# A change to a kernel

A Trainium2 kernel in Tile for eight cores. Each change is traced through the code before it is run; then its result is given, and at the end why.

## The inputs

From the reference program:

~~~python
D_MODEL = 1024
BATCH = 1
SEQ = 1024
DEPTH = 1
CHUNK = 64
POOL_WIDTH = 512
POOL_WINDOWS = (2, 4, 8, 16)
POOL_GROUPS = len(POOL_WINDOWS)
POOL_GROUP_DIM = POOL_WIDTH // POOL_GROUPS
HEAD_DIM = 64
N_Q_HEADS = 8
N_KV_HEADS = 2
GQA_GROUP = N_Q_HEADS // N_KV_HEADS
WINDOW = 128
WINDOW_CHUNKS = WINDOW // CHUNK
ROPE_THETA = 500000.0
ROT_DIM = HEAD_DIM // 4
Q_WIDTH = N_Q_HEADS * HEAD_DIM
KV_WIDTH = N_KV_HEADS * HEAD_DIM
IN_WIDTH = POOL_WIDTH + Q_WIDTH + 2 * KV_WIDTH + 2 * D_MODEL
SPLITS = (POOL_WIDTH,
          POOL_WIDTH + Q_WIDTH,
          POOL_WIDTH + Q_WIDTH + KV_WIDTH,
          POOL_WIDTH + Q_WIDTH + 2 * KV_WIDTH,
          POOL_WIDTH + Q_WIDTH + 2 * KV_WIDTH + D_MODEL)
PEER_HEADS = 8
PEER_QDIM = 256
PEER_HALF = PEER_QDIM // 2
N_KEYS = 128
N_EXPERTS = N_KEYS * N_KEYS
PEER_TOPK = 16
PEER_BLOCK = 128
EPS = 1e-6
kernel_name = "chunk_causal_pool_swa_peer_hybrid"
_drawn_inputs = setup_float32
def setup_float32(seed: int = 0) -> dict:
    key = jax.random.key(0)
    ks = jax.random.split(key, 17)
    f32 = jnp.float32
    n = lambda k, shape: jax.random.normal(k, shape, f32)
    return {
        "x": n(ks[0], (BATCH, SEQ, D_MODEL)),
        "g_mix": 1.0 + 0.02 * n(ks[1], (DEPTH, D_MODEL)),
        "w_in": n(ks[2], (DEPTH, D_MODEL, IN_WIDTH)) * D_MODEL ** -0.5,
        "w_pool_grp": n(ks[3], (DEPTH, POOL_GROUPS, POOL_GROUP_DIM, POOL_GROUP_DIM)) * POOL_GROUP_DIM ** -0.5,
        "pool_scale": 1.0 + 0.02 * n(ks[4], (DEPTH, POOL_WIDTH)),
        "attn_sinks": 0.5 * n(ks[5], (DEPTH, N_Q_HEADS)),
        "w_branch_pool": n(ks[6], (DEPTH, POOL_WIDTH, D_MODEL)) * POOL_WIDTH ** -0.5,
        "w_branch_attn": n(ks[7], (DEPTH, Q_WIDTH, D_MODEL)) * Q_WIDTH ** -0.5,
        "w_out": n(ks[8], (DEPTH, D_MODEL, D_MODEL)) * D_MODEL ** -0.5,
        "g_ffn": 1.0 + 0.02 * n(ks[9], (DEPTH, D_MODEL)),
        "w_peer_q": n(ks[10], (DEPTH, D_MODEL, PEER_HEADS * PEER_QDIM)) * D_MODEL ** -0.5,
        "peer_keys_1": n(ks[11], (DEPTH, N_KEYS, PEER_HALF)) * PEER_HALF ** -0.5,
        "peer_keys_2": n(ks[12], (DEPTH, N_KEYS, PEER_HALF)) * PEER_HALF ** -0.5,
        "expert_down": n(ks[13], (DEPTH, N_EXPERTS, D_MODEL)) * D_MODEL ** -0.5,
        "expert_up": n(ks[14], (DEPTH, N_EXPERTS, D_MODEL)) * PEER_HEADS ** -0.5,
        "g_final": 1.0 + 0.02 * n(ks[15], (D_MODEL,)),
    }
def setup_float32(seed=0):
    import zlib
    import numpy as np
    out = dict(_drawn_inputs(seed))
    spreads = {}
    factors = {'g_mix': 2.83, 'pool_scale': 9.47, 'attn_sinks': 64.0, 'g_final': 23.536, 'g_ffn': 22.391}
    for name, (base, spread) in spreads.items():
        noise = np.random.default_rng([zlib.crc32(name.encode()), seed]).standard_normal(out[name].shape)
        drawn = base * np.exp(spread * noise) if base else spread * noise
        out[name] = __import__('jax').numpy.asarray(drawn.astype(out[name].dtype))
    for name, factor in factors.items():
        out[name] = (out[name] * factor).astype(out[name].dtype)
    return out
def setup_inputs():
    return {k: jnp.asarray(v).astype(jnp.bfloat16) for k, v in setup_float32(0).items()}
~~~

## The kernel

This version passes the check below. Parts that the changes do not touch are left out, as marked.

~~~python
import numpy as np
import ml_dtypes
import concourse.bass as bass
import concourse.tile as tile
from concourse import mybir
BF = mybir.dt.bfloat16
F32 = mybir.dt.float32
I32 = mybir.dt.int32
ACTF = mybir.ActivationFunctionType
ALU = mybir.AluOpType
AX = mybir.AxisListType
CORES = ("core_a", "core_b", "hbm")
GROUPS = [list(range(8))]
CAND = [(0, 1, 16), (1, 2, 8), (2, 3, 5), (3, 4, 4), (4, 5, 3), (5, 8, 2), (8, 16, 1)]
NCAND = sum((a1 - a0) * nb for a0, a1, nb in CAND)
def input_shard_spec():
    return {
        "expert_down": (None, CORES, None),
        "expert_up": (None, CORES, None),
        "w_peer_q": (None, None, CORES),
    }
def _tables():
# ... lines 23 to 46 left out
    sel = np.zeros((128, 2, 32), np.float32)
# ... lines 48 to 59 left out
class _Mem:
    def __init__(self, pool, ranges):
        self.pool = pool
        self.free = [[a * 1024, b * 1024] for a, b in ranges]
    def tile(self, shape, dtype, name, at=None):
        n = int(np.prod(shape[1:])) * (2 if dtype == BF else 4)
        n = (n + 31) // 32 * 32
        if at is None:
            for r in self.free:
                if r[1] - r[0] >= n:
                    off = r[0]
                    r[0] += n
                    break
            else:
                raise ValueError(f"no room for {name}: {n}")
        else:
            off = int(at * 1024)
        return self.pool.tile(shape, dtype, name=name, offset=off)
def kernel(tc, ins, outs):
# ... lines 79 to 91 left out
    sy, ve, sc, pe, gp = nc.sync, nc.vector, nc.scalar, nc.tensor, nc.gpsimd
# ... lines 93 to 98 left out
    with ExitStack() as top:
        cp = top.enter_context(tc.tile_pool(name="const", bufs=1))
        def load(t, src, eng=sy):
            eng.dma_start(out=t, in_=src)
        tps = top.enter_context(tc.tile_pool(name="tps", bufs=2, space=bass.MemoryType.PSUM))
        ps = pps = top.enter_context(tc.tile_pool(name="ps", bufs=3, space=bass.MemoryType.PSUM))
        pb = top.enter_context(tc.tile_pool(name="pb", bufs=3, space=bass.MemoryType.PSUM))
        mp = top.enter_context(tc.tile_pool(name="mem", bufs=1))
        pp = _Mem(mp, [(132, 160)])
        pl = _Mem(mp, [(116, 132), (160, 188)])
        x_own = cp.tile([128, 1024], BF, name="x_own")
        x_win = pp.tile([128, 1024], BF, name="x_win")
        w_qkv = pp.tile([128, 8, 768], BF, name="w_qkv", at=64)
        idb = cp.tile([128, 128], BF, name="idb")
# ... lines 113 to 120 left out
        rope_o = pp.tile([128, 32], F32, name="rope_o")
        rope_w = pp.tile([64, 32], F32, name="rope_w")
        vecs = pp.tile([12, 128], BF, name="vecs")
        load(vecs[0:8], ins["g_mix"][0].rearrange("(k p) -> k p", p=128), gp)
        load(vecs[8:12], ins["pool_scale"][0].rearrange("(k p) -> k p", p=128), gp)
        sk_all = pp.tile([128, 8], BF, name="sk_all")
# ... lines 127 to 129 left out
        maskr = pp.tile([128, 64], BF, name="maskr")
        load(maskr[:], mask_d[bass.ds(pid, 1), :].to_broadcast((128, 64)))
        w_p = pp.tile([128, 8, 512], BF, name="w_p", at=76)
        load(w_p[:], w_in[:, :, 0:512])
        w_gp = pp.tile([128, 8, 1024], BF, name="w_gp", at=32)
        load(w_gp[:], w_in[:, :, 1280:2304])
        w_grp = pl.tile([128, 4, 128], BF, name="w_grp")
        band = pl.tile([128, 4, 128], BF, name="band")
        bandh = pl.tile([64, 4, 128], BF, name="bandh")
# ... lines 139 to 141 left out
        w_ga = pp.tile([128, 8, 1024], BF, name="w_ga", at=48)
        load(w_ga[:], w_in[:, :, 2304:3328])
        w_bp = pp.tile([128, 4, 1024], BF, name="w_bp", at=84)
        load(w_bp[:], ins["w_branch_pool"][0].rearrange("(g d) n -> d g n", g=4))
        w_ba = pp.tile([128, 4, 1024], BF, name="w_ba", at=92)
# ... lines 147 to 149 left out
        w_out = pp.tile([128, 8, 1024], BF, name="w_out", at=100)
# ... lines 151 to 153 left out
        g_ffn = pl.tile([128, 1024], BF, name="g_ffn")
        load(g_ffn[:], ins["g_ffn"][0:1, :].to_broadcast((128, 1024)))
        kb = cp.tile([128, 2, 128], BF, name="kb")
        load(kb[:, 0], ins["peer_keys_1"][0])
        load(kb[:, 1], ins["peer_keys_2"][0])
        wq = pp.tile([128, 8, 256], BF, name="wq", at=0)
        load(wq[:], ins["w_peer_q"][0].rearrange("(k p) n -> p k n", p=128))
        dn = ins["expert_down"][0].rearrange("(e p) d -> p e d", p=128)
        D = [pp.tile([128, 4, 1024], BF, name=f"D{q}", at=32 + 8 * q) for q in range(4)]
        for q in range(2):
            load(D[q][:], dn[:, 4 * q:4 * q + 4])
        cslot = cp.tile([128, NCAND], I32, name="cslot")
        load(cslot[:], cslot_d[:, :])
        sinkt = pp.tile([128, 2, 2, 2], BF, name="sinkt")
# ... lines 168 to 171 left out
        iota_k = cp.tile([128, 128], I32, name="iota_k")
        gp.iota(iota_k[:], pattern=[[1, 128]], base=0, channel_multiplier=0)
        iota_e = cp.tile([128, 128, 16], BF, name="iota_e")
        gp.tensor_copy(iota_e[:], iota_k[:].unsqueeze(2).to_broadcast((128, 128, 16)))
        nhalf = cp.tile([128, 2], F32, name="nhalf")
        gp.memset(nhalf[:], -0.5)
        wu = cp.tile([128, 256], BF, name="wu")
        ve.memset(wu[:], 0.0)
        wu_ps = pb.tile([128, 256], F32, name="wu_ps", tag="pb")
        for _ in range(28):
            pe.matmul(wu_ps[:], lhsT=wu[:, 0:128], rhs=wu[:], start=True, stop=True)
        def rstd(r, ss, p0=0, ss2=None):
            ve.tensor_scalar(out=r, in0=ss, scalar1=1e-6 if ss2 is None else ss2, scalar2=None if ss2 is None else 1e-6,
                             op0=ALU.add, op1=ALU.bypass if ss2 is None else ALU.add)
            gp.tensor_tensor(out=r, in0=r, in1=nhalf[p0:p0 + r.shape[0], 0:r.shape[1]], op=ALU.pow)
        def mean_sq(junk, x, acc):
            sc.activation(junk, x, ACTF.Square, scale=1.0 / 32, accum_out=acc)
        junk = pl.tile([128, 1024], F32, name="junk")
        hT = pp.tile([128, 8, 192], BF, name="hT")
        gT = pp.tile([128, 12], F32, name="gT")
        tpv = tps.tile([128, 8, 128], BF, name="tp", tag="tp")
# ... lines 193 to 195 left out
        tp1 = tps.tile([128, 8, 128], BF, name="tp", tag="tp")
        for k in range(8):
            pe.transpose(tp1[:, k], x_own[:, 128 * k:128 * k + 128], idb[:])
        ve.tensor_tensor(out=hT[:, :, 64:192], in0=tp1[:], in1=gT[:, 0:8].unsqueeze(2).to_broadcast((128, 8, 128)),
                         op=ALU.mult)
        tp2 = tps.tile([128, 8, 128], BF, name="tp", tag="tp")
        for k in range(8):
            pe.transpose(tp2[:, k, 0:64], x_win[0:64, 128 * k:128 * k + 128], idb[0:64, 0:64])
        ve.tensor_tensor(out=hT[:, :, 0:64], in0=tp2[:, :, 0:64],
                         in1=gT[:, 0:8].unsqueeze(2).to_broadcast((128, 8, 64)), op=ALU.mult)
        ssx = pp.tile([128, 2], F32, name="ssx")
        r2 = pp.tile([128, 2], F32, name="r2")
# ... lines 208 to 210 left out
        rh = pp.tile([128, 1], F32, name="rh")
        ve.tensor_scalar(out=rh[:], in0=r2[:, 0:1], scalar1=0.5, scalar2=None, op0=ALU.mult)
        r_o, r_w = r2[:, 0:1], r2[:, 1:2]
        def mm8(ps, lo, hi, w, c0, c1):
            for k in range(8):
                pe.matmul(ps, lhsT=hT[:, k, lo:hi], rhs=w[:, k, c0:c1], start=(k == 0), stop=(k == 7))
        q_ps = pps.tile([128, 512], F32, name="q_ps", tag="ps")
        mm8(q_ps[:], 64, 192, w_qkv, 0, 512)
        kv_ps = pps.tile([128, 512], F32, name="kv_ps", tag="ps")
        mm8(kv_ps[:, 0:256], 64, 192, w_qkv, 512, 768)
        kvw_ps = pps.tile([128, 512], F32, name="kvw_ps", tag="ps")
        mm8(kvw_ps[:, 0:256], 0, 128, w_qkv, 512, 768)
        q_sb = pp.tile([128, 4, 2, 64], BF, name="q_sb")
        k_sb = pp.tile([128, 2, 64], BF, name="k_sb")
        kw_sb = pp.tile([64, 2, 64], BF, name="kw_sb")
        v_own = pp.tile([128, 128], BF, name="v_own")
        v_win = pp.tile([128, 128], BF, name="v_win")
        def rope(ps, nh, n, tab, r, tag):
            a = pl.tile([n, nh, 16], F32, name="ra_" + tag)
            b = pl.tile([n, nh, 16], F32, name="rb_" + tag)
            bc = lambda lo, hi: tab[:, lo:hi].unsqueeze(1).to_broadcast((n, nh, hi - lo))
            for o, i, lo, hi in ((a[:], ps[:, :, 0:16], 0, 16), (b[:, :, 0:8], ps[:, :, 8:16], 16, 24),
                                 (b[:, :, 8:16], ps[:, :, 0:8], 24, 32)):
                ve.scalar_tensor_tensor(out=o, in0=i, scalar=r, in1=bc(lo, hi), op0=ALU.mult, op1=ALU.mult)
            return a, b
# ... lines 236 to 245 left out
        ve.tensor_tensor(out=k_sb[:, :, 0:16], in0=a[:], in1=b[:], op=ALU.add)
        sc.mul(kw_sb[:, :, 16:64], kvw[:, :, 16:64], r_w[0:64])
        a, b = rope(kvw, 2, 64, rope_w[:], r_w[0:64], "kw")
        ve.tensor_tensor(out=kw_sb[:, :, 0:16], in0=a[:], in1=b[:], op=ALU.add)
        sc.mul(v_own[:], kv_ps[:, 128:256], r_o)
        sc.mul(v_win[:], kvw_ps[:, 128:256], r_w)
        qT = pp.tile([128, 2, 4, 64], BF, name="qT")
        kT = pp.tile([128, 192], BF, name="kT")
        tp3 = tps.tile([128, 8, 128], BF, name="tp", tag="tp")
# ... lines 255 to 261 left out
        exps = pp.tile([128, 8, 128], BF, name="exps")
        mx = pp.tile([128, 8], F32, name="mx")
        negm = pp.tile([128, 8], F32, name="negm")
        rs = pp.tile([128, 8], F32, name="rs")
        es = pp.tile([128, 8], F32, name="es")
        rinv = pp.tile([128, 8], F32, name="rinv")
        PT = pp.tile([128, 8, 128], BF, name="PT")
# ... lines 269 to 271 left out
        for g in range(2):
            h4 = slice(4 * g, 4 * g + 4)
            s_ps = pb.tile([128, 2, 2, 128], F32, name="s_ps", tag="pb")
# ... lines 275 to 282 left out
            ve.scalar_tensor_tensor(out=mx[:, h4], in0=mx[:, h4], scalar=0.125, in1=sk8[:, h4], op0=ALU.mult, op1=ALU.max)
            ve.tensor_scalar(out=negm[:, h4], in0=mx[:, h4], scalar1=-1.0, scalar2=None, op0=ALU.mult)
            for bk in range(4 * g, 4 * g + 4):
                sc.activation(exps[:, bk], s_ps[:, bk // 2 % 2, bk % 2], ACTF.Exp, bias=negm[:, bk:bk + 1],
                              scale=0.125, accum_out=rs[:, bk:bk + 1])
            ve.tensor_tensor(out=es[:, h4], in0=sk8[:, h4], in1=mx[:, h4], op=ALU.subtract)
            sc.activation(es[:, h4], es[:, h4], ACTF.Exp)
            ve.tensor_tensor(out=rs[:, h4], in0=rs[:, h4], in1=es[:, h4], op=ALU.add)
            ve.reciprocal(rinv[:, h4], rs[:, h4])
            ve.tensor_tensor(out=exps[:, h4], in0=exps[:, h4], in1=rinv[:, h4].unsqueeze(2).to_broadcast((128, 4, 128)),
                             op=ALU.mult)
        pw_ps = pps.tile([128, 512], F32, name="pw_ps", tag="ps")
        mm8(pw_ps[0:64], 0, 64, w_p, 0, 512)
        p_ps = pps.tile([128, 512], F32, name="p_ps", tag="ps")
        mm8(p_ps[:], 64, 192, w_p, 0, 512)
        p_hi = pp.tile([128, 512], BF, name="p_hi")
        p_lo = pp.tile([128, 512], BF, name="p_lo")
        pw_hi = pp.tile([64, 512], BF, name="pw_hi")
        pw_lo = pp.tile([64, 512], BF, name="pw_lo")
        sc.mul(p_hi[:], p_ps[:], r_o)
        ve.scalar_tensor_tensor(out=p_lo[:], in0=p_ps[:], scalar=r_o, in1=p_hi[:], op0=ALU.mult, op1=ALU.subtract)
        sc.mul(pw_hi[:], pw_ps[0:64], r_w[0:64])
        ve.scalar_tensor_tensor(out=pw_lo[:], in0=pw_ps[0:64], scalar=r_w[0:64], in1=pw_hi[:], op0=ALU.mult,
                                op1=ALU.subtract)
        pl_ps = pb.tile([128, 4, 128], F32, name="pl_ps", tag="pb")
        for g in range(4):
            cs = slice(128 * g, 128 * g + 128)
            pe.matmul(pl_ps[:, g], lhsT=p_hi[:, cs], rhs=band[:, g], start=True, stop=False)
            pe.matmul(pl_ps[:, g], lhsT=p_lo[:, cs], rhs=band[:, g], start=False, stop=False)
            pe.matmul(pl_ps[:, g], lhsT=pw_hi[:, cs], rhs=bandh[:, g], start=False, stop=False)
            pe.matmul(pl_ps[:, g], lhsT=pw_lo[:, cs], rhs=bandh[:, g], start=False, stop=True)
        pl_hi = pp.tile([128, 4, 128], BF, name="pl_hi")
        pl_lo = pp.tile([128, 4, 128], BF, name="pl_lo")
        sc.copy(pl_hi[:], pl_ps[:])
        ve.tensor_tensor(out=pl_lo[:], in0=pl_ps[:], in1=pl_hi[:], op=ALU.subtract)
        yg_ps = pb.tile([128, 4, 128], F32, name="yg_ps", tag="pb")
        for g in range(4):
            pe.matmul(yg_ps[:, g], lhsT=w_grp[:, g], rhs=pl_hi[:, g], start=True, stop=False)
            pe.matmul(yg_ps[:, g], lhsT=w_grp[:, g], rhs=pl_lo[:, g], start=False, stop=True)
        yg = pp.tile([128, 4, 128], F32, name="yg")
        yg_hi = pp.tile([128, 4, 128], BF, name="yg_hi")
        yg_lo = pp.tile([128, 4, 128], BF, name="yg_lo")
        ve.tensor_tensor(out=yg[:], in0=yg_ps[:], in1=psc.unsqueeze(2).to_broadcast((128, 4, 128)), op=ALU.mult)
        sc.copy(yg_hi[:], yg[:])
        ve.tensor_tensor(out=yg_lo[:], in0=yg[:], in1=yg_hi[:], op=ALU.subtract)
        tp4 = tps.tile([128, 8, 128], BF, name="tp", tag="tp")
        for bk in range(8):
            pe.transpose(tp4[:, bk], exps[:, bk], idb[:])
        ve.tensor_copy(PT[:], tp4[:])
        a_ps = pb.tile([128, 4, 128], F32, name="a_ps", tag="pb")
        for c in range(2):
            v = v_win if c == 0 else v_own
            for g in range(2):
                for jp in range(2):
                    pe.matmul(a_ps[64 * g:64 * g + 64, 2 * jp:2 * jp + 2, 64 * c:64 * c + 64],
                              lhsT=v[:, 64 * g:64 * g + 64], rhs=PT[:, 4 * g + 2 * c + jp],
                              start=True, stop=True)
        aT = pp.tile([128, 4, 128], BF, name="aT")
        ve.tensor_copy(aT[:], a_ps[:])
        th = {}
        for nm, w in (("gp", w_gp), ("ga", w_ga)):
            for hf in range(2):
                g_ps = pps.tile([128, 512], F32, name="g_ps", tag="ps")
                mm8(g_ps[:], 64, 192, w, 512 * hf, 512 * hf + 512)
                th[nm, hf] = pl.tile([128, 512], F32, name=f"th_{nm}{hf}")
                sc.activation(th[nm, hf][:], g_ps[:], ACTF.Tanh, scale=rh[:])
        m_sb = pl.tile([128, 1024], BF, name="m_sb")
        mT = pl.tile([128, 8, 128], BF, name="mT")
        for hf in range(2):
            cs = slice(512 * hf, 512 * hf + 512)
            yp_ps = pb.tile([128, 512], F32, name="yp_ps", tag="pb")
            for g in range(4):
                pe.matmul(yp_ps[:], lhsT=yg_hi[:, g], rhs=w_bp[:, g, cs], start=(g == 0), stop=False)
                pe.matmul(yp_ps[:], lhsT=yg_lo[:, g], rhs=w_bp[:, g, cs], start=False, stop=(g == 3))
            ya_ps = pb.tile([128, 512], F32, name="ya_ps", tag="pb")
            for g in range(4):
                pe.matmul(ya_ps[:], lhsT=aT[:, g], rhs=w_ba[:, g, cs], start=(g == 0), stop=(g == 3))
            t0, t1 = th["gp", hf], th["ga", hf]
            ve.scalar_tensor_tensor(out=t1[:], in0=t1[:], scalar=1.0, in1=ya_ps[:], op0=ALU.add, op1=ALU.mult)
            ve.scalar_tensor_tensor(out=t0[:], in0=t0[:], scalar=1.0, in1=yp_ps[:], op0=ALU.add, op1=ALU.mult)
            ve.tensor_tensor(out=m_sb[:, cs], in0=t0[:], in1=t1[:], op=ALU.add)
            tp5 = tps.tile([128, 8, 128], BF, name="tp", tag="tp")
            for k in range(4 * hf, 4 * hf + 4):
                pe.transpose(tp5[:, k], m_sb[:, 128 * k:128 * k + 128], idb[:])
            sc.copy(mT[:, 4 * hf:4 * hf + 4], tp5[:, 4 * hf:4 * hf + 4])
        x1 = cp.tile([128, 1024], F32, name="x1")
        ssf = pl.tile([128, 2], F32, name="ssf")
        r_f = cp.tile([128, 1], F32, name="r_f")
        o_pss = [pps.tile([128, 512], F32, name="o_ps", tag="ps") for _ in range(2)]
# ... lines 372 to 376 left out
        hf32 = pl.tile([128, 1024], F32, name="hf32")
        hb = pl.tile([128, 1024], BF, name="hb")
        h_T = cp.tile([128, 8, 128], BF, name="h_T")
        for hf in range(2):
            cs = slice(512 * hf, 512 * hf + 512)
            ve.scalar_tensor_tensor(out=x1[:, cs], in0=o_pss[hf][:], scalar=0.5, in1=x_own[:, cs], op0=ALU.mult, op1=ALU.add)
            mean_sq(junk[:, cs], x1[:, cs], ssf[:, hf:hf + 1])
            (gp, ve)[hf].tensor_tensor(out=hf32[:, cs], in0=x1[:, cs], in1=g_ffn[:, cs], op=ALU.mult)
        rstd(r_f[:], ssf[:, 0:1], 0, ssf[:, 1:2])
        ve.tensor_scalar(out=hb[:, 0:512], in0=hf32[:, 0:512], scalar1=r_f[:], scalar2=None, op0=ALU.mult)
        sc.mul(hb[:, 512:1024], hf32[:, 512:1024], r_f[:])
        for hf in range(2):
            tp6 = tps.tile([128, 8, 128], BF, name="tp", tag="tp")
            for k in range(4):
                kk = 4 * hf + k
                pe.transpose(tp6[:, k], hb[:, 128 * kk:128 * kk + 128], idb[:])
            (ve.tensor_copy, sc.copy)[hf](h_T[:, 4 * hf:4 * hf + 4], tp6[:, 0:4])
        ep = _Mem(mp, [(184, 189)])
        hA = ep.tile([128, 8, 8, 128], BF, name="hA", at=64)
        GrP = [ep.tile([128, 2, 8, 16, 16], BF, name=f"GrP{g}", at=(80, 88, 132, 140)[g]) for g in range(4)]
        Gr = [GrP[j // 2][:, j % 2] for j in range(8)]
        Yr = [ep.tile([128, 1024], BF, name=f"Yr{j}", at=96 + 2 * j if j < 2 else 144 + 2 * j) for j in range(8)]
        Or = hA[:].rearrange("p r k t -> p r (k t)")
        up_src = ins["expert_up"][0].rearrange("(e p) d -> p e d", p=128)
        cc = top.enter_context(tc.collective(
            replica_groups=GROUPS, sems=27,
            shared_outs=[hA[:]] + [t[:] for t in GrP] + [t[:] for t in Yr]))
        sh, sx, sg, sY, sO = cc.sems[0:4], cc.sems[4], cc.sems[5:13], cc.sems[13:22], cc.sems[22:27]
        for qk in range(4):
            kh = slice(2 * qk, 2 * qk + 2)
            cc.remote_dma_broadcast_einops(hA[:, :, kh], h_T[:, kh], remote_sem=sh[qk], repeat="R p k t -> S p R k t")
        for q in (2, 3):
            gp.tensor_copy(D[q][0:1, 0, 0:8], h_T[0:1, 0, 0:8])
            load(D[q][:], dn[:, 4 * q:4 * q + 4])
        g_fin = cp.tile([128, 1024], BF, name="g_fin")
        sel = cp.tile([128, 2, 32], BF, name="sel")
        load(g_fin[:], ins["g_final"][:].unsqueeze(0).to_broadcast((128, 1024)))
        load(sel[:], sel_d[:, :, :])
        kT2 = ep.tile([128, 2, 128], BF, name="kT2")
        tpk = tps.tile([128, 8, 128], BF, name="tp", tag="tp")
        for i in range(2):
            pe.transpose(tpk[:, i], kb[:, i], idb[:])
        ve.tensor_copy(kT2[:], tpk[:, 0:2])
        PEO = mybir.EngineType.PE
        acts = [ep.tile([128, 4, 8, 128], BF, name=f"act{q}", at=100 + 8 * q) for q in range(4)]
        dTs = {}
        top.enter_context(tc.manual_schedule(engines={PEO}))
        def down_t(e):
            tpd = tps.tile([128, 8, 128], BF, name="tp", tag="tp")
            for k in range(8):
                pe.transpose(tpd[:, k], D[e // 4][:, e % 4, 128 * k:128 * k + 128], idb[:])
            dTs[e] = ep.tile([128, 8, 128], BF, name=f"dT{e}", at=108 + 2 * e if e < 4 else 16 + 2 * (e % 6) if e % 6 < 4 else 172 + 2 * (e % 6))
            (sc.copy if e > 7 or e % 2 else ve.tensor_copy)(dTs[e][:], tpd[:])
        aps = {}
        def down_mm(e, hf, ks=range(8)):
            if ks[0] == 0:
                aps[0] = ps.tile([128, 4, 128], F32, name="ac_ps", tag="ps")
            for k in ks:
                pe.matmul(aps[0][:], lhsT=dTs[e][:, k], rhs=hA[:, 4 * hf:4 * hf + 4, k], start=(k == 0), stop=(k == 7))
            if ks[-1] == 7:
                sc.activation(acts[e // 4][:, e % 4, 4 * hf:4 * hf + 4], aps[0][:], ACTF.Gelu_apprx_tanh)
        AB = {}
        def onehot(j):
            tt = slice(16 * j, 16 * j + 16)
            A = ep.tile([128, 128, 16], BF, name=f"A{j}", at=(160, 24)[j % 2])
            B = ep.tile([128, 128, 16], BF, name=f"B{j}", at=(164, 28)[j % 2])
            bc = lambda i: slots[:, i, tt].unsqueeze(1).to_broadcast((128, 128, 16))
            ve.tensor_tensor(out=B[:], in0=iota_e[:], in1=bc(1), op=ALU.is_equal)
            ve.tensor_tensor(out=A[:], in0=iota_e[:], in1=bc(0), op=ALU.is_equal)
            ve.tensor_tensor(out=A[:], in0=A[:], in1=bc(2), op=ALU.mult)
            AB[j] = A, B, ep.tile([128, 128, 16], BF, name=f"Gs{j}", at=168 + 4 * (j % 2))
        def gmat(j, q):
            A, B, Gs = AB[j]
            g_ps = pb.tile([128, 4, 128], F32, name="gg_ps", tag="pb")
            for t in range(4):
                pe.matmul(g_ps[:, t], lhsT=B[:, :, 4 * q + t], rhs=A[:, :, 4 * q + t], start=True, stop=True)
            (sc.copy if q % 2 else ve.tensor_copy)(Gs[:, :, 4 * q:4 * q + 4].rearrange("p i t -> p t i"), g_ps[:])
            if q == 3:
                cc.remote_dma_broadcast_einops(Gr[j], Gs[:], remote_sem=sg[j], rearrange="R p (S i) t -> S p R i t",
                                               sizes={"i": 16})
        for e in range(8):
            down_t(e)
        sp = ep.tile([128, 16, 128], F32, name="sp", at=124)
        qh = ep.tile([128, 2, 1024], BF, name="qh", at=116)
        ql = ep.tile([128, 2, 1024], BF, name="ql", at=120)
        q_pss = [(ps, pb)[i % 2].tile([128, 512], F32, name="pq_ps", tag=("ps", "pb")[i % 2]) for i in range(4)]
        for kh in range(4):
            cc.wait_inc(sh[kh], 16, acquire=[hA[:, :, 2 * kh:2 * kh + 2]])
            for th_ in range(2):
                for f in range(2):
# ... lines 467 to 469 left out
        for th_ in range(2):
            for f in range(2):
                cs = slice(512 * th_, 512 * th_ + 512)
                sc.copy(qh[:, f, cs], q_pss[2 * th_ + f][:])
                ve.tensor_tensor(out=ql[:, f, cs], in0=q_pss[2 * th_ + f][:], in1=qh[:, f, cs], op=ALU.subtract)
        v16 = ep.tile([128, 16, 16], F32, name="v16")
        def scores(t2):
            s_ps = pb.tile([128, 4, 128], F32, name="ps_ps", tag="pb")
            for i in range(4):
                tk, f = 2 * t2 + i // 2, i % 2
                ts_ = slice(128 * tk, 128 * tk + 128)
                pe.matmul(s_ps[:, i], lhsT=qh[:, f, ts_], rhs=kT2[:, f], start=True, stop=False)
                pe.matmul(s_ps[:, i], lhsT=ql[:, f, ts_], rhs=kT2[:, f], start=False, stop=True)
            for i in range(4):
                ve.scalar_tensor_tensor(
# ... lines 485 to 491 left out
        def select():
            ii = ep.tile([128, 16, 16], I32, name="ii", at=4)
            ve.tensor_scalar(out=ii[:], in0=v16[:].bitcast(I32), scalar1=127, scalar2=None, op0=ALU.bitwise_and)
            i16x = ep.tile([128, 2, 16, 8, 16], BF, name="i16x", at=116)
            iv = ii[:].rearrange("p (h f) a -> p f a h", f=2)
            for f in range(2):
                gp.tensor_copy(i16x[:, f], iv[:, f].unsqueeze(3).to_broadcast((128, 16, 8, 16)))
            cand = ep.tile([128, 8, NCAND], F32, name="cand", at=5)
            vv = v16[:].rearrange("p (h f) a -> p f h a", f=2)
            k0 = 0
            for a0, a1, nb in CAND:
# ... lines 503 to 505 left out
                i1 = vv[:, 1, :, 0:nb].unsqueeze(2).to_broadcast((128, 8, na, nb))
                ve.tensor_tensor(out=o, in0=i0, in1=i1, op=ALU.add)
                k0 += na * nb
            ve.scalar_tensor_tensor(
                out=cand[:].bitcast(I32), in0=cand[:].bitcast(I32), scalar=-256,
                in1=cslot[:].unsqueeze(1).to_broadcast((128, 8, NCAND)), op0=ALU.bitwise_and, op1=ALU.bitwise_or)
            t16 = ep.tile([128, 8, 16], F32, name="t16")
            for h in range(8):
                ve.max(out=t16[:, h, 0:8], in_=cand[:, h])
                ve.match_replace(out=cand[:, h], in_to_replace=t16[:, h, 0:8], in_values=cand[:, h], imm_value=-3e38)
                ve.max(out=t16[:, h, 8:16], in_=cand[:, h])
            gt = ep.tile([128, 8, 16], F32, name="gt", at=7.5)
            ve.tensor_tensor(out=gt[:], in0=t16[:], in1=t16[:, :, 0:1].to_broadcast((128, 8, 16)), op=ALU.subtract)
            sc.activation(gt[:], gt[:], ACTF.Exp)
            ab_i = ep.tile([128, 2, 128], I32, name="ab_i", at=6.625)
            ab = ep.tile([128, 2, 128], BF, name="ab")
            tf = t16[:].rearrange("p h k -> p (h k)").bitcast(I32)
            ve.tensor_scalar(out=ab_i[:, 0], in0=tf, scalar1=4, scalar2=15, op0=ALU.logical_shift_right, op1=ALU.bitwise_and)
            ve.tensor_scalar(out=ab_i[:, 1], in0=tf, scalar1=15, scalar2=None, op0=ALU.bitwise_and)
            ve.tensor_copy(ab[:], ab_i[:])
            iota_a = ep.tile([128, 16, 128], BF, name="iota_a", at=176)
            gp.tensor_copy(iota_a[:], iota_k[:, 0:16].unsqueeze(2).to_broadcast((128, 16, 128)))
            eq = res["eq"] = ep.tile([128, 2, 16, 128], BF, name="eq", at=160)
            for f in range(2):
                ve.tensor_tensor(out=eq[:, f], in0=ab[:, f].unsqueeze(1).to_broadcast((128, 16, 128)),
                                 in1=iota_a[:], op=ALU.is_equal)
            ve.tensor_tensor(out=eq[:], in0=eq[:], in1=i16x[:].rearrange("p f a h k -> p f a (h k)"), op=ALU.mult)
            for n in (8, 4, 2, 1):
                ve.tensor_tensor(out=eq[:, :, 0:n], in0=eq[:, :, 0:n], in1=eq[:, :, n:2 * n], op=ALU.add)
            gs = ep.tile([128, 8], F32, name="gs")
            gb = res["gb"] = ep.tile([128, 128], BF, name="gb")
            ve.tensor_reduce(out=gs[:], in_=gt[:], op=ALU.add, axis=AX.X)
            ve.reciprocal(gs[:], gs[:])
            ve.tensor_tensor(out=gb[:].rearrange("p (h k) -> p h k", k=16), in0=gt[:],
                             in1=gs[:].unsqueeze(2).to_broadcast((128, 8, 16)), op=ALU.mult)
        scores(0)
        scores(1)
        up = [ep.tile([128, 4, 1024], BF, name=f"up{q}", at=8 * q) for q in range(2)]
        def load_up(q):
            load(up[q][:], up_src[:, 4 * q:4 * q + 4])
        load_up(1)
        for e in range(16):
            j = e - 7
            for hf in range(2):
                for kk in range(2):
                    down_mm(e, hf, range(4 * kk, 4 * kk + 4))
                    if 0 <= j < 8:
                        gmat(j, 2 * hf + kk)
                    if hf == 0 and kk == 1:
                        if 4 <= e < 12:
                            down_t(e + 4)
                if e == 0:
# ... lines 558 to 560 left out
            if e == 5:
                eq, gb = res["eq"], res["gb"]
                tps1 = tps.tile([128, 8, 128], BF, name="tp", tag="tp")
                pe.transpose(tps1[:, 0], eq[:, 0, 0], idb[:])
                pe.transpose(tps1[:, 1], eq[:, 1, 0], idb[:])
                pe.transpose(tps1[:, 2], gb[:], idb[:])
                mine = ep.tile([128, 3, 128], BF, name="mine")
                ve.tensor_copy(mine[:], tps1[:, 0:3])
                slots = Yr[7][:, 0:384].rearrange("p (i t) -> p i t", i=3)
                cc.remote_dma_broadcast_einops(Yr[7][:, 0:384], mine[:].rearrange("p i t -> p (i t)"), remote_sem=sx,
                                               rearrange="R (S a) n -> S (R a) n", sizes={"a": 16})
                cc.wait_inc(sx, 16, acquire=[Yr[7][:, 0:384]])
                load_up(0)
                onehot(0)
                onehot(1)
            if 0 <= j < 6:
                onehot(j + 2)
            if e == 11:
                up.append(ep.tile([128, 4, 1024], BF, name="up2", at=48))
                load_up(2)
        up.append(ep.tile([128, 4, 1024], BF, name="up3", at=24))
        load_up(3)
        Wt, Yt = {}, {}
        def weight(j):
            cc.wait_inc(sg[j], 16, acquire=[Gr[j]])
            W = Wt[j] = ep.tile([128, 16, 8, 16], BF, name=f"W{j}", at=32 + 4 * (j % 2))
            for q in range(4):
                es_ = slice(4 * q, 4 * q + 4)
                ve.tensor_tensor(out=W[:, es_], in0=acts[q][:, :, :, 16 * j:16 * j + 16],
                                 in1=Gr[j][:, :, es_].rearrange("p r i t -> p i r t"), op=ALU.mult)
        def up_mm(j, hf, es=range(16)):
            if hf == 0:
                Yt[j] = ep.tile([128, 1024], BF, name=f"Y{j}", at=40 + 2 * (j % 2))
            cs = slice(512 * hf, 512 * hf + 512)
            if es[0] == 0:
                yps[0] = ps.tile([128, 512], F32, name="y_ps", tag="ps")
            for e in es:
                pe.matmul(yps[0][:], lhsT=Wt[j][:, e].rearrange("p r t -> p (r t)"), rhs=up[e // 4][:, e % 4, cs],
                          start=(e == 0), stop=(e == 15))
            if es[-1] != 15:
                return
            if j == 7 and hf == 1:
                sc.copy(Yt[j][:, 512:768], yps[0][:, 0:256])
                ve.tensor_copy(Yt[j][:, 768:1024], yps[0][:, 256:512])
            else:
                sc.copy(Yt[j][:, cs], yps[0][:])
            if j == 7 and hf == 0:
                xh, xl = ep.tile([128, 1024], BF, name="xh", at=160), ep.tile([128, 1024], BF, name="xl", at=162)
                sc.copy(xh[:], x1[:])
                gp.tensor_tensor(out=xl[:], in0=x1[:], in1=xh[:], op=ALU.subtract)
                fin["x"] = xh, xl
            if j == 7:
                cc.remote_dma_broadcast_einops(Yr[j][:, cs], Yt[j][:, cs], remote_sem=sY[7 + hf],
                                               rearrange="R (S a) n -> S (R a) n", sizes={"a": 16})
            elif hf == 1:
                cc.remote_dma_broadcast_einops(Yr[j][:], Yt[j][:], remote_sem=sY[j], rearrange="R (S a) n -> S (R a) n",
                                               sizes={"a": 16})
        yps, fin = [None], {}
        def finish(g, js):
            rows = slice(32 * g, 32 * g + 32)
            key = js[-1]
            xo = ep.tile([128, 1024], F32, name=f"xo{key}", at=44 if key != 7 else 164)
            ob = ep.tile([128, 1024], BF, name=f"ob{key}", at=176 + 2 * (key // 2 % 2) if key != 7 else 168)
            ss = cp.tile([128, 3], F32, name="ss", tag="ss")
            fin[key] = xo, ob, ss
            f_pss = []
            for hf in range(2):
                cs = slice(512 * hf, 512 * hf + 512)
                f_ps = pb.tile([128, 512], F32, name="fi_ps", tag="pb")
                f_pss.append(f_ps)
                if key == 7:
                    for i in range(2):
                        pe.matmul(f_ps[rows], lhsT=idb[:, rows], rhs=fin["x"][i][:, cs], start=(i == 0), stop=False)
            for hf in range(2):
                cs = slice(512 * hf, 512 * hf + 512)
                f_ps = f_pss[hf]
                for jj in js:
                    if jj == 7:
                        cc.wait_inc(sY[jj + hf], 16, acquire=[Yr[jj][:, cs]])
                    elif hf == 0:
                        cc.wait_inc(sY[jj], 16, acquire=[Yr[jj][:]])
                    pe.matmul(f_ps[rows], lhsT=sel[:, jj % 2], rhs=Yr[jj][:, cs], start=(jj == js[0] and jj != 7),
                              stop=(jj == js[-1]))
                if key == 7:
                    src = f_ps[rows]
                else:
                    ve.tensor_tensor(out=xo[rows, cs], in0=f_ps[rows], in1=x1[rows, cs], op=ALU.add)
                    src = xo[rows, cs]
                mean_sq(ob[rows, cs], src, ss[rows, hf:hf + 1])
                ve.tensor_tensor(out=xo[rows, cs], in0=src, in1=g_fin[rows, cs], op=ALU.mult)
        def scale(g, js):
            rows = slice(32 * g, 32 * g + 32)
            key = js[-1]
            xo, ob, ss = fin[key]
            rstd(ss[rows, 2:3], ss[rows, 0:1], 32 * g, ss[rows, 1:2])
            ve.tensor_scalar(out=ob[rows, 0:512], in0=xo[rows, 0:512], scalar1=ss[rows, 2:3], scalar2=None, op0=ALU.mult)
            sc.mul(ob[rows, 512:1024], xo[rows, 512:1024], ss[rows, 2:3])
            ar = slice(16 * js[0], 16 * js[-1] + 16)
            cc.remote_dma_broadcast_einops(Or[ar], ob[ar], remote_sem=sO[(1, 3, 5, 6, 7).index(key)],
                                           repeat="R p n -> S p R n")
        out_v = out[:, :].rearrange("(r a) n -> a r n", r=8)
        def store(js):
            ar = slice(16 * js[0], 16 * js[-1] + 16)
            cc.wait_inc(sO[(1, 3, 5, 6, 7).index(js[-1])], 16, acquire=[Or[ar]])
            load(out_v[ar], Or[ar])
        top.enter_context(tc.manual_schedule(engines={PEO, mybir.EngineType.DVE}))
        weight(0)
        for j in range(8):
            if j < 7:
                weight(j + 1)
            up_mm(j, 0)
            if j >= 2 and j % 2 == 0:
                finish(j // 2 - 1, (j - 2, j - 1))
                scale(j // 2 - 1, (j - 2, j - 1))
            if j == 7:
                finish(3, (6,))
            up_mm(j, 1)
            if j >= 3 and j % 2 == 1:
                store((j - 3, j - 2))
        scale(3, (6,))
        store((6,))
        finish(3, (7,))
        scale(3, (7,))
        store((7,))
~~~

## The check

Each version is built for the chip and then run in the instruction-level simulator with its race detector on. The run must end, and the outputs must be finite and agree with the reference within bounds. A version can fail by a data race, a semaphore race, a deadlock, NaN or inf, wrong values, a read of memory that it has not written, or a refusal by the build. The simulator fills memory that was never written with NaN and refuses most reads of bytes that still belong to an earlier tile. Tile gives a tile its slot at its first write; tiles of one tag take their slots in the order in which the code first writes them, while other ready work may be reordered; a deadlock over slots is found when the kernel is built. The race detector takes semaphore waits and drains, with what follows from them, as order. Queue order serves between TensorE's matmuls and transposes, except in the row-tile case below; on another engine it does not order a compute instruction's write after an earlier compute instruction's read, whatever the distance. It also counts as data races, when nothing orders them, two engines on one PSUM bank and 32-partition quadrant, reads included; two matmuls from different row tiles of one tiling mode into one bank and quadrant; and two Pool instructions in which different Q7 cores both read or both write the same 16 partitions, the cores being counted from each operand's start partition. A wait on an engine's compute instruction covers its earlier compute instructions. Most reads of SBUF or PSUM bytes last written under another tensor's name are refused, padding included.

## Change 1, to the kernel above

~~~diff
--- before.py
+++ after.py
@@ -420,13 +420,14 @@
         PEO = mybir.EngineType.PE
         acts = [ep.tile([128, 4, 8, 128], BF, name=f"act{q}", at=100 + 8 * q) for q in range(4)]
         dTs = {}
-        top.enter_context(tc.manual_schedule(engines={PEO}))
+        top.enter_context(tc.manual_schedule(engines={PEO, mybir.EngineType.DVE}))
         def down_t(e):
-            tpd = tps.tile([128, 8, 128], BF, name="tp", tag="tp")
+            pool, tag = (tps, "tp") if e > 7 or e % 2 == 0 else (pb, "pb")
+            tpd = pool.tile([128, 8, 128], BF, name="tp", tag=tag)
             for k in range(8):
                 pe.transpose(tpd[:, k], D[e // 4][:, e % 4, 128 * k:128 * k + 128], idb[:])
             dTs[e] = ep.tile([128, 8, 128], BF, name=f"dT{e}", at=108 + 2 * e if e < 4 else 16 + 2 * (e % 6) if e % 6 < 4 else 172 + 2 * (e % 6))
-            (sc.copy if e > 7 or e % 2 else ve.tensor_copy)(dTs[e][:], tpd[:])
+            (sc.copy if e > 7 or e % 3 == 1 else ve.tensor_copy)(dTs[e][:], tpd[:])
         aps = {}
         def down_mm(e, hf, ks=range(8)):
             if ks[0] == 0:
@@ -436,15 +437,18 @@
             if ks[-1] == 7:
                 sc.activation(acts[e // 4][:, e % 4, 4 * hf:4 * hf + 4], aps[0][:], ACTF.Gelu_apprx_tanh)
         AB = {}
-        def onehot(j):
+        def onehot(j, step):
             tt = slice(16 * j, 16 * j + 16)
-            A = ep.tile([128, 128, 16], BF, name=f"A{j}", at=(160, 24)[j % 2])
-            B = ep.tile([128, 128, 16], BF, name=f"B{j}", at=(164, 28)[j % 2])
             bc = lambda i: slots[:, i, tt].unsqueeze(1).to_broadcast((128, 128, 16))
-            ve.tensor_tensor(out=B[:], in0=iota_e[:], in1=bc(1), op=ALU.is_equal)
-            ve.tensor_tensor(out=A[:], in0=iota_e[:], in1=bc(0), op=ALU.is_equal)
-            ve.tensor_tensor(out=A[:], in0=A[:], in1=bc(2), op=ALU.mult)
-            AB[j] = A, B, ep.tile([128, 128, 16], BF, name=f"Gs{j}", at=168 + 4 * (j % 2))
+            if step == 0:
+                AB[j] = [ep.tile([128, 128, 16], BF, name=f"{n}{j}", at=a[j % 2])
+                         for n, a in (("A", (160, 24)), ("B", (164, 28)), ("Gs", (168, 172)))]
+            A, B, _ = AB[j]
+            if step == 0:
+                ve.tensor_tensor(out=A[:], in0=iota_e[:], in1=bc(0), op=ALU.is_equal)
+                gp.tensor_tensor(out=A[:], in0=A[:], in1=bc(2), op=ALU.mult)
+            else:
+                ve.tensor_tensor(out=B[:], in0=iota_e[:], in1=bc(1), op=ALU.is_equal)
         def gmat(j, q):
             A, B, Gs = AB[j]
             g_ps = pb.tile([128, 4, 128], F32, name="gg_ps", tag="pb")
@@ -551,6 +555,8 @@
                     down_mm(e, hf, range(4 * kk, 4 * kk + 4))
                     if 0 <= j < 8:
                         gmat(j, 2 * hf + kk)
+                    if 0 <= j < 7 and kk == 0:
+                        onehot(j + 1, hf)
                     if hf == 0 and kk == 1:
                         if 4 <= e < 12:
                             down_t(e + 4)
@@ -571,10 +577,8 @@
                                                rearrange="R (S a) n -> S (R a) n", sizes={"a": 16})
                 cc.wait_inc(sx, 16, acquire=[Yr[7][:, 0:384]])
                 load_up(0)
-                onehot(0)
-                onehot(1)
-            if 0 <= j < 6:
-                onehot(j + 2)
+                onehot(0, 0)
+                onehot(0, 1)
             if e == 11:
                 up.append(ep.tile([128, 4, 1024], BF, name="up2", at=48))
                 load_up(2)
@@ -599,11 +603,7 @@
                           start=(e == 0), stop=(e == 15))
             if es[-1] != 15:
                 return
-            if j == 7 and hf == 1:
-                sc.copy(Yt[j][:, 512:768], yps[0][:, 0:256])
-                ve.tensor_copy(Yt[j][:, 768:1024], yps[0][:, 256:512])
-            else:
-                sc.copy(Yt[j][:, cs], yps[0][:])
+            sc.copy(Yt[j][:, cs], yps[0][:])
             if j == 7 and hf == 0:
                 xh, xl = ep.tile([128, 1024], BF, name="xh", at=160), ep.tile([128, 1024], BF, name="xl", at=162)
                 sc.copy(xh[:], x1[:])
@@ -619,42 +619,61 @@
         def finish(g, js):
             rows = slice(32 * g, 32 * g + 32)
             key = js[-1]
-            xo = ep.tile([128, 1024], F32, name=f"xo{key}", at=44 if key != 7 else 164)
-            ob = ep.tile([128, 1024], BF, name=f"ob{key}", at=176 + 2 * (key // 2 % 2) if key != 7 else 168)
-            ss = cp.tile([128, 3], F32, name="ss", tag="ss")
-            fin[key] = xo, ob, ss
+            xo = ep.tile([128, 1024], F32, name=f"xo{key}", at=44)
+            xg = ep.tile([128, 1024], F32, name=f"xg{key}", at=164)
+            ob = ep.tile([128, 1024], BF, name=f"ob{key}", at=176 + 2 * (key % 4 // 2) if key != 7 else 168)
+            ss = cp.tile([128, 3], F32, name="ss", tag="ss", bufs=2)
+            fin[key] = xg, ob, ss
             f_pss = []
             for hf in range(2):
                 cs = slice(512 * hf, 512 * hf + 512)
-                f_ps = pb.tile([128, 512], F32, name="fi_ps", tag="pb")
-                f_pss.append(f_ps)
-                if key == 7:
-                    for i in range(2):
-                        pe.matmul(f_ps[rows], lhsT=idb[:, rows], rhs=fin["x"][i][:, cs], start=(i == 0), stop=False)
+                f_pss.append(pb.tile([128, 512], F32, name="fi_ps", tag="pb"))
+                for jj in js:
+                    if hf == 0:
+                        cc.wait_inc(sY[jj], 16, acquire=[Yr[jj][:]])
+                    pe.matmul(f_pss[hf][rows], lhsT=sel[:, jj % 2], rhs=Yr[jj][:, cs], start=(jj == js[0]),
+                              stop=(jj == js[-1]))
+                ve.tensor_tensor(out=xo[rows, cs], in0=f_pss[hf][rows], in1=x1[rows, cs], op=ALU.add)
             for hf in range(2):
                 cs = slice(512 * hf, 512 * hf + 512)
-                f_ps = f_pss[hf]
-                for jj in js:
-                    if jj == 7:
-                        cc.wait_inc(sY[jj + hf], 16, acquire=[Yr[jj][:, cs]])
-                    elif hf == 0:
-                        cc.wait_inc(sY[jj], 16, acquire=[Yr[jj][:]])
-                    pe.matmul(f_ps[rows], lhsT=sel[:, jj % 2], rhs=Yr[jj][:, cs], start=(jj == js[0] and jj != 7),
-                              stop=(jj == js[-1]))
-                if key == 7:
-                    src = f_ps[rows]
-                else:
-                    ve.tensor_tensor(out=xo[rows, cs], in0=f_ps[rows], in1=x1[rows, cs], op=ALU.add)
-                    src = xo[rows, cs]
-                mean_sq(ob[rows, cs], src, ss[rows, hf:hf + 1])
-                ve.tensor_tensor(out=xo[rows, cs], in0=src, in1=g_fin[rows, cs], op=ALU.mult)
+                mean_sq(ob[rows, cs], xo[rows, cs], ss[rows, hf:hf + 1])
+                ve.tensor_tensor(out=xg[rows, cs], in0=xo[rows, cs], in1=g_fin[rows, cs], op=ALU.mult)
+        def finish7():
+            rows = slice(96, 128)
+            xg = ep.tile([128, 1024], F32, name="xg7", at=168)
+            ob = ep.tile([128, 1024], BF, name="ob7", at=172)
+            ss = cp.tile([128, 3], F32, name="ss7")
+            ss4 = cp.tile([128, 3], F32, name="ss74")
+            fin[7] = xg, ob, ss
+            parts = [(0, 512), (512, 768), (768, 1024)]
+            f_pss = []
+            for i, (c0, c1) in enumerate(parts):
+                f_ps = (pb if i else ps).tile([128, 512], F32, name="fi_ps", tag="pb" if i else "ps")
+                f_pss.append(f_ps)
+                for n in range(2):
+                    pe.matmul(f_ps[rows, 0:c1 - c0], lhsT=idb[:, rows], rhs=fin["x"][n][:, c0:c1], start=(n == 0), stop=False)
+            for i, (c0, c1) in enumerate(parts):
+                if i < 2:
+                    cc.wait_inc(sY[7 + i], 16, acquire=[Yr[7][:, 512 * i:512 * i + 512]])
+                f = f_pss[i][rows, 0:c1 - c0]
+                pe.matmul(f, lhsT=sel[:, 1], rhs=Yr[7][:, c0:c1], start=False, stop=True)
+            for i in (0, 2, 1):
+                c0, c1 = parts[i]
+                f = f_pss[i][rows, 0:c1 - c0]
+                if i < 2:
+                    mean_sq(ob[rows, c0:c1], f, ss4[rows, i:i + 1])
+                ve.tensor_tensor(out=xg[rows, c0:c1], in0=f, in1=g_fin[rows, c0:c1], op=ALU.mult)
+                if i == 2:
+                    mean_sq(ob[rows, c0:c1], f, ss4[rows, i:i + 1])
+            ve.tensor_tensor(out=ss[rows, 0:1], in0=ss4[rows, 0:1], in1=ss4[rows, 1:2], op=ALU.add)
+            fin["ss2"] = ss4[rows, 2:3]
         def scale(g, js):
             rows = slice(32 * g, 32 * g + 32)
             key = js[-1]
-            xo, ob, ss = fin[key]
-            rstd(ss[rows, 2:3], ss[rows, 0:1], 32 * g, ss[rows, 1:2])
-            ve.tensor_scalar(out=ob[rows, 0:512], in0=xo[rows, 0:512], scalar1=ss[rows, 2:3], scalar2=None, op0=ALU.mult)
-            sc.mul(ob[rows, 512:1024], xo[rows, 512:1024], ss[rows, 2:3])
+            xg, ob, ss = fin[key]
+            rstd(ss[rows, 2:3], ss[rows, 0:1], 32 * g, ss[rows, 1:2] if key != 7 else fin["ss2"])
+            ve.tensor_scalar(out=ob[rows, 0:576], in0=xg[rows, 0:576], scalar1=ss[rows, 2:3], scalar2=None, op0=ALU.mult)
+            sc.mul(ob[rows, 576:1024], xg[rows, 576:1024], ss[rows, 2:3])
             ar = slice(16 * js[0], 16 * js[-1] + 16)
             cc.remote_dma_broadcast_einops(Or[ar], ob[ar], remote_sem=sO[(1, 3, 5, 6, 7).index(key)],
                                            repeat="R p n -> S p R n")
@@ -663,7 +682,6 @@
             ar = slice(16 * js[0], 16 * js[-1] + 16)
             cc.wait_inc(sO[(1, 3, 5, 6, 7).index(js[-1])], 16, acquire=[Or[ar]])
             load(out_v[ar], Or[ar])
-        top.enter_context(tc.manual_schedule(engines={PEO, mybir.EngineType.DVE}))
         weight(0)
         for j in range(8):
             if j < 7:
@@ -674,11 +692,11 @@
                 scale(j // 2 - 1, (j - 2, j - 1))
             if j == 7:
                 finish(3, (6,))
+                scale(3, (6,))
             up_mm(j, 1)
             if j >= 3 and j % 2 == 1:
                 store((j - 3, j - 2))
-        scale(3, (6,))
         store((6,))
-        finish(3, (7,))
+        finish7()
         scale(3, (7,))
         store((7,))
~~~

### Trace

1. The diff, hunk by hunk.
 - `manual_schedule` gains DVE from the expert phase on.
 - `down_t`: odd e below 8 uses `pb`/"pb" instead of `tps`/"tp"; the copy engine goes by `e % 3`.
 - `onehot(j, step)`: A in step 0, its multiply on `gp`; B in step 1; same offsets.
 - Loop: `onehot(j + 1, hf)` after `gmat` for j 0 to 6; only `onehot(0, ·)` at e == 5.
 - `up_mm`: one ACT copy for the last half.
 - `finish`: `xo` at 44, new `xg` at 164, `ss` with `bufs=2`.
 - `finish7`: three PSUM tiles, `xg7` at 168, `ob7` at 172, `ss7`, `ss74`.
 - `scale`: split at 576, `fin["ss2"]`.
 - The later `manual_schedule` goes; `scale(3,(6,))` moves before `up_mm(7,1)`.

2. DVE order. Does program order make DVE wait for something that only later DVE work enables? The start is copies for e = 0, 2, 3, 5, 6, then `ql`, scores and `select`. Each reads earlier PE, ACT or Pool results. At e == 5 comes `mine`, then `onehot(0)`, which needs `cc.wait_inc(sx, 16, ...)`. Every core's `mine` precedes its own wait, so no ring of cores forms. From e = 7 the sequence is gmat(j,0) copy, A of j+1, gmat(j,2) copy, B of j+1. No printed line points backwards. The scores and select bodies and the e == 0 calls are partly left out, so their inner order is not judged.

3. PSUM slots in `down_t`. `tpd` is 8·128·2 = 2048 bytes, one bank, equal to the other "pb" tiles; the pools hold 2+3+3 = 8 banks. The "pb" order is e = 1, 3, 5, 7, then two of `q_pss`, then scores. Tile e=7 reuses the slot of e=1, released by an ACT copy; the first q tile takes the slot of e=3, released by a DVE copy issued before `ql`. Both releases come ahead of the PE write that needs them, and no slot cycle appears. Each `dTs[e]` is still copied whole, under its own name.

4. One-hot trips.
 - At e=5, A0 is 160–164 and B0 164–168 KiB, over `eq` (8 KiB at 160), whose transposes precede.
 - At e=7, gmat(0) reads A0/B0 while A1 (24) and B1 (28) are written. dT tiles there end at 16+2·3+2 = 24, and `up1` ends at 16, so nothing overlaps.
 - At e=8, A2 takes A0's bytes. A0's last reader is gmat(0,3) at e=7, earlier on PE, and Tile releases on it. B2 is alike.
 - At e=13, j=6 writes A7/B7; gmat(7) reads them at e=14. `load_up(3)` over 24–32 follows the loop.
 All eight indices are produced, each before its reader.

5. The Pool multiply. `gp.tensor_tensor(out=A[:], in0=A[:], in1=bc(2), op=ALU.mult)` is bf16 in SBUF with no PSUM operand; the Trainium skill's GPSIMD page lists the elementwise operation as slower, not illegal. Does the DVE compare precede it, and PE follow it? Both are tracked accesses to tile A, so Tile puts semaphores on them. All operands start at partition 0, so each Q7 core stays in its own 16 partitions, and successive A tiles use different bytes.

6. Could a peer overwrite `slots` in Yr[7] while Pool or DVE still reads it at e=13? A peer's send into Yr[7] follows its `up_mm(7, 0)`, which needs `weight(7)` and `sg[7]` from this core as well. That increment follows gmat(7), which follows the A7 multiply and B7 compare, the final slot readers. The chain closes the remote race.

7. `finish` for keys 1, 3, 5, 6. Bytes: `xo` 44–48 (Y ends at 44, up2 starts at 48); `xg` 164–168 (B6's last reader is gmat(6) at e=13; `xl` ends at 164). `ob`: key%4//2 gives 0, 1, 0, 1, hence 176, 178, 176, 178. For key 1 PE writes half 0, DVE adds, PE writes half 1, DVE adds, then ACT squares and DVE writes all of `xg`. `xg3` needs `scale(0)` finished, which precedes it on DVE and has an ACT part with no dependence on later work. `ss` alternates over two slots: its accumulators fill columns 0 and 1 before `rstd` reads them, and column 2 is written there.

8. Space in `cp`. Printed tiles: 2048+256+512+224+512+4096+32+512+4096+32+2048+2048+128 = 16544, plus `ss` at 2·32 and two new 32s = 16672 bytes. With 189·1024 = 193536 this is 210208, against about 208 KiB. Left-out tiles are not counted, but the growth is only 96 bytes; about 2,600 remain on printed lines.

9. `finish7`. Parts are (0,512), (512,768), (768,1024), covering 1024 columns. Part 0 takes a "ps" bank, parts 1 and 2 two "pb" banks, so the accumulation groups sit in three distinct banks. In each, the identity matmul of `xh` has start=True, `xl` adds, and `sel[:, 1]` adds last; 7 % 2 = 1 agrees. The PSUM page of the Trainium skill says a first matmul clears the whole bank on its quadrant; one group per bank makes that harmless. Waits: i=0 takes sY[7] for columns 0–511, i=1 takes sY[8] for 512–1023; part 2 lies within the latter and follows it on PE.

10. Is the square sum whole and ordered? ss4 columns 0, 1, 2 get one part each; ss col 0 = ss4 0 + 1, and `rstd` adds `fin["ss2"]` = column 2 and 1e-6. All are written on rows 96–127 before use. ACT squares and DVE products read the same PSUM banks; Tile serializes same-bank pairs, so no collision. `xg7` at 168–172 and `ob7` at 172–174 succeed Gs6 and Gs7; Tile waits for their release. Slots: key 6 used two "pb" tiles, both freed by its DVE adds, ahead of `finish7`.

11. Moved `scale(3,(6,))`. It writes Or[96:112] with sO index 3, read by `store((6,))` after its wait; Or aliases hA. A peer reaches it after sY[6] from every core, hence after this core's expert matmuls have read hA. `up_mm(7, 1)` uses no DVE now, so no DVE instruction of it waits on the move. In `scale`, 0–576 and 576–1024 tile the row exactly. The single ACT copy of Yt[7] still precedes its send.

12. Weighing. No fault survives the trace. The riskiest new access is the Pool multiply reading slots in Yr[7], closed by the chain through `cc.wait_inc(sg[j], 16, ...)`. Next are the `bufs=2` argument on `cp.tile` and the hidden DVE order inside scores and select, where a build refusal or deadlock would come first. A pass is the likelier forecast.

Verdict before the run: it passes the check (chance of passing: 79 in 100).

### Result

The version deadlocked.

~~~text
concourse.bass_interp.DeadlockException: Deadlock detected!
Tile up2_1422 (needed by I-1423, InstDMACopy from kernel.py::102) is waiting for a slot of tag 'offset=49152 bytes=8192 bufs=1 align_bytes=32' of pool 'mem' (bufs=1); all of that tag's slots are held by D2_165.
Tile ab_i_924 (needed by I-926, InstTensorScalarPtr from kernel.py::527) is waiting for a slot of tag 'offset=6784 bytes=1024 bufs=1 align_bytes=32' of pool 'mem' (bufs=1); live tiles on the bytes of that tag's free slots: gt_921.
If the tiles on a line above must be live at the same time, raise bufs= for their tag or give some of them another tag.
If tiles on the same bytes must be live at the same time, give one of them other bytes, for example with offset= or a larger ring window.
Core 0, ins I-927, InstTensorScalarPtr from kernel.py::528 deadlocked waiting for instruction I-926, InstTensorScalarPtr from kernel.py::527 to start in instruction I-927
Core 0, ins I-928, InstTensorCopy from kernel.py::529 deadlocked waiting for instruction I-927, InstTensorScalarPtr from kernel.py::528 to complete in instruction I-928
Core 0, ins I-928, InstTensorCopy from kernel.py::529 deadlocked waiting for instruction I-926, InstTensorScalarPtr from kernel.py::527 to complete in instruction I-928
Core 0, ins I-932, InstTensorTensor from kernel.py::534 deadlocked waiting for instruction I-928, InstTensorCopy from kernel.py::529 to complete in instruction I-932
Core 0, ins I-933, InstTensorTensor from kernel.py::534 deadlocked waiting for instruction I-928, InstTensorCopy from kernel.py::529 to complete in instruction I-933
Core 0, ins I-933, InstTensorTensor from kernel.py::534 deadlocked waiting for instruction I-932, InstTensorTensor from kernel.py::534 to start in instruction I-933
Core 0, ins I-934, InstTensorTensor from kernel.py::536 deadlocked waiting for instruction I-932, InstTensorTensor from kernel.py::534 to complete in instruction I-934
[cut]
~~~

## Trying a fix

The message (cut at its end) has `ab_i`, at offset 6784, waiting while `gt` is live. `ab_i` holds 2·128·4 = 1024 bytes, 6784 to 7808; `gt` holds 512 from 7680. They share 128 bytes. `gt` is read last by the `gb` product, which stands after the `ab_i` writes on DVE. The early DVE entry in `manual_schedule` fixes that order, so the first `ab_i` write waits for a later DVE instruction; formerly the reduce and product could go first. The `up2` line is a consequence: `D2`'s last transposes follow those of `eq` and `gb` on PE. `ab_i` needs bytes dead by then. `cand` fills 5120 to 6720 and its last `ve.max` comes earlier, so offset 5 KiB serves without moving computation. No other printed overlap shows this slip.

~~~diff
--- before.py
+++ after.py
@@ -522,5 +522,5 @@
             ve.tensor_tensor(out=gt[:], in0=t16[:], in1=t16[:, :, 0:1].to_broadcast((128, 8, 16)), op=ALU.subtract)
             sc.activation(gt[:], gt[:], ACTF.Exp)
-            ab_i = ep.tile([128, 2, 128], I32, name="ab_i", at=6.625)
+            ab_i = ep.tile([128, 2, 128], I32, name="ab_i", at=5)
             ab = ep.tile([128, 2, 128], BF, name="ab")
             tf = t16[:].rearrange("p h k -> p (h k)").bitcast(I32)
~~~

At 5 KiB `ab_i` covers 5120 to 6144, inside `cand` and clear of `ii`, which ends at 5120, and of `gt`. Its only new wait is for DVE work that stands earlier. No space is added, and `up0` still waits for every tile below 8 KiB. A second order fault could sit behind this one, in the one-hot loop or the `finish` calls, but their printed slot reuses all point backwards, which makes a pass likelier. Chance of passing: 80 in 100.

The patched version passed the check.

The check passed, so one offset cures the deadlock, and no second fault lay behind it. Nothing of the change is given up; the patch adds reuse of `cand`'s bytes, whose printed readers stand earlier on DVE. The left-out lines of `select` were not seen, and the patched version was not run on a chip. Writing the reduce, reciprocal and `gb` product before `ab_i` would be another place to mend, untested here.

## Why change 1 failed

The rule that decides comes from the code and the message: a tile cannot take bytes that a live tile holds, and a tile is live until its last use has finished. Under `manual_schedule` an engine keeps program order, so if one of its instructions waits for a release that depends on a later instruction of that engine, the release never comes.

The passing kernel had the same overlap. Only PE was manual while `select` was ordered, as DVE joined just before `weight(0)`, so the scheduler could place the readers of `gt` before `ab_i`.

On a chip. The build stops while the instructions are being ordered, so no program exists and nothing reaches a chip.

The trace in hindsight. Step 2 went wrong. It asked exactly whether program order makes DVE wait for later DVE work, then answered "No printed line points backwards" and set the rest aside as partly left out. The lines that decide are printed: `gt` with `at=7.5`, `ab_i` with `at=6.625`, and the `tensor_reduce` of `gt` after the write of `ab_i`. Data dependences were followed there, but release of bytes was not.

Steps 3, 4 and 7 did check slot or byte reuse, but for PSUM, the one-hots and the finish tiles; no step formed these ranges in `select`. Step 12 counted the order inside `select` only as a hidden risk. The space sum of step 8 holds, but a total cannot show two tiles placed on shared bytes. The patched version moves one offset and leaves the order of the instructions alone.

To carry over. When a change puts an engine under manual scheduling, list the tiles that share bytes or a slot in the code it now covers. Where the engine makes the first write of the later tile, or waits for it, check that no use of the earlier tile, on any engine, is or depends on an instruction that the engine has only after that point.
